# A change to a kernel

A Trainium2 kernel in raw Bass. Each change is traced through the code before it is run; then its result is given, and at the end why.

## The inputs

From the reference program:

~~~python
D_MODEL = 1024
BATCH = 1
SEQ = 512
DEPTH = 2
GRID_W = 64
CTX_LEN = 256
HEAD_DIM = 64
ROPE_THETA = 10000.0
EPS = 1e-6
Q_BLOCK = 128
A_Q_HEADS = 8
A_KV_HEADS = 2
A_WIDTH = A_Q_HEADS * HEAD_DIM
A_KV_WIDTH = A_KV_HEADS * HEAD_DIM
B_WIDTH = D_MODEL // 2
B_WINDOWS = (2, 4, 8, 16)
B_GROUPS = len(B_WINDOWS)
B_GROUP_W = B_WIDTH // B_GROUPS
EVEN_IN = A_WIDTH + 2 * A_KV_WIDTH + B_WIDTH
EVEN_MIX = A_WIDTH + B_WIDTH
C_Q_HEADS = 16
C_KV_HEADS = 4
C_WIDTH = C_Q_HEADS * HEAD_DIM
C_KV_WIDTH = C_KV_HEADS * HEAD_DIM
ODD_IN = C_WIDTH + 2 * C_KV_WIDTH
WINDOW = 128
N_SIDE = WINDOW // Q_BLOCK
BAND_BLOCKS = 2 * N_SIDE + 1
BAND_LEN = BAND_BLOCKS * Q_BLOCK
FFN_HIDDEN = int(math.ceil(8 * D_MODEL / 3 / 256)) * 256
N_EVEN = (DEPTH + 1) // 2
N_ODD = DEPTH // 2
NORM_EPS = 1e-6
A_HEADS = 8
A_NOPE = 64
A_ROPE = 32
A_KV_RANK = 128
A_V_DIM = 64
A_SCALE = (A_NOPE + A_ROPE) ** -0.5
IDX_HEADS = 8
IDX_DIM = 64
TOPK_MAX = 256
B_HEADS = 4
B_QK_DIM = 64
C_HEADS = 16
def setup_inputs(seed=0):
    out = dict(first_inputs(seed))
    for name, value in second_inputs(seed + 1).items():
        if name != "x":
            out[name + "_2"] = value
    return out
def setup_inputs(seed=0):
    import zlib
    import numpy as np
    out = dict(_drawn_inputs(seed))
    spreads = {}
    factors = {'g_pre_mix': 2.685,
     'we_q_gain': 8.0,
     'we_k_gain': 8.0,
     'wo_sink': 64.0,
     'norm_mix_2': 6.447,
     'norm_ffn_2': 6.014,
     'norm_final_2': 8.096,
     'ev_kv_gain_2': 8.0,
     'ev_lambda_2': 7.579,
     'ev_subln_2': 8.0,
     'od_cmp_pe_2': 4.639}
    for name, (base, spread) in spreads.items():
        noise = np.random.default_rng([zlib.crc32(name.encode()), seed]).standard_normal(out[name].shape)
        drawn = base * np.exp(spread * noise) if base else spread * noise
        out[name] = __import__('jax').numpy.asarray(drawn.astype(out[name].dtype))
    for name, factor in factors.items():
        out[name] = (out[name] * factor).astype(out[name].dtype)
    return out
~~~

## The kernel

This version passes the check below. Parts that the changes do not touch are left out, as marked.

~~~python
import math
from contextlib import ExitStack, contextmanager
import numpy as np
import concourse.bass as bass
from concourse import mybir
F32 = mybir.dt.float32
F32R = mybir.dt.float32r
BF16 = mybir.dt.bfloat16
ALU = mybir.AluOpType
ACT = mybir.ActivationFunctionType
AX = mybir.AxisListType
P = 128
D = 1024
DC = D // P
SEQ = 512
CTX = 256
TOK = SEQ + CTX
# ... lines 18 to 29 left out
X_ONLY = [(0, SEQ)]
X_CTX = [(0, SEQ), (SEQ, TOK)]
FFN_CHUNKS = [(0, 8), (8, 16), (16, 22)]
# ... lines 33 to 40 left out
    def __init__(self, eng, sem):
        self.eng, self.sem, self.n, self.i, self.per, self.base = eng, sem, 0, None, 0, 0
# ... lines 43 to 48 left out
    def link(self, ins):
        self.eng.wait_ge(self.sem, self.mark(ins))
# ... lines 51 to 65 left out
        self.sems = {}
# ... lines 67 to 90 left out
    def at(self, name, shape, dt, offset):
        return self.nc.alloc_sbuf_tensor_at(name, shape, dt, offset=self.base0 + offset)
# ... lines 93 to 95 left out
    def __init__(self, kit):
        self.kit = kit
        self.prev = self.next = None
        kit.stages.append(self)
    def sync(self, sp):
        pass
    def tensor(self, pe):
        pass
    def vector(self, dve, chain):
        pass
    def scalar(self, act, chain):
        pass
    def gpsimd(self, pool, chain):
        pass
# ... lines 110 to 117 left out
    def gpsimd(self, pool, chain):
        k = self.kit
        ahead = {"w_lo_ready": 2, "slab_mm": 2, "psum_free0": 1, "psum_free1": 1, "o_free": 2}
        for name in k.counted:
            pool.sem_inc(k.sems[name], 1 + ahead.get(name, 0))
class Pre:
    def __init__(self, kit, cols, shift, groups, hi, lo, twice=False):
        self.kit, self.cols, self.shift, self.groups, self.hi, self.lo, self.twice = kit, cols, shift, groups, hi, lo, twice
        self.T = groups[-1][1]
        self.shift_at = (SEQ, TOK + 2) if twice else (self.T,)
        self.b = {n: kit.reserve(n, c) for n, c in (("pre_hi", DC), ("pre_lo", DC), ("mean_ready", 1), ("r_ready", 1))}
# ... lines 129 to 139 left out
            dve.wait_ge(self.kit.sems["pre_hi"], self.b["pre_hi"] + 1)
            for at in self.shift_at:
                dve.tensor_tensor(self.lo[:, :, at:at + 2], src if n == 2 else src.to_broadcast([P, DC, 2]), self.hi[:, :, at:at + 2].bitcast(F32), ALU.subtract)
    def columns(self, t0, t1):
        return slice(t0 + 2, t1 + 2) if self.twice and t0 >= SEQ else slice(t0, t1)
    def act_hi(self, act, c, m=None):
        k = self.kit
        at = slice(c, c + 1) if isinstance(c, int) else bass.ds(c, 1)
        for j, (t0, t1) in enumerate(self.groups):
            ins = act.activation(self.hi[:, at, self.columns(t0, t1)], k.x[:, at, t0:t1], ACT.Identity, bias=0.0, scale=self.cols[:, j, at])
        ins.then_inc(k.sems["pre_hi"], 1)
    def dve_lo(self, dve, c):
        k = self.kit
        at = slice(c, c + 1) if isinstance(c, int) else bass.ds(c, 1)
        dve.wait_ge(k.sems["pre_hi"], c + (self.b["pre_hi"] + 1))
        for j, (t0, t1) in enumerate(self.groups):
            ins = dve.scalar_tensor_tensor(self.lo[:, at, self.columns(t0, t1)], k.x[:, at, t0:t1], self.cols[:, j, at], self.hi[:, at, self.columns(t0, t1)].bitcast(F32), ALU.mult, ALU.subtract)
        ins.then_inc(k.sems["pre_lo"], 1)
    def act_factor(self, act, chain):
        k, T = self.kit, self.T
        act.wait_ge(k.sems["mean_ready"], self.b["mean_ready"] + 1)
        inverse_root(act, chain, k, k.n_r[:, :T], flat(k.ps[:, 4:6])[:, :T]).then_inc(k.sems["r_ready"], 1)
class Modulation(Stage):
    TILES = 16
# ... lines 164 to 170 left out
        self.pre = Pre(kit, kit.scale_mix[:, 0], kit.shift_mix[:, 0], X_CTX, kit.h_hi, kit.h_lo)
    def sync(self, sp):
        k = self.kit
        def chunk(c):
            sp.dma_start(k.mod_ring[:, c], self.w[c]).then_inc(k.sems[f"mod_in{c}"], 16)
        for dst, src in self.cols_in:
            sp.dma_start(dst, src).then_inc(k.sems["cols_in"], 16)
        chunk(0)
        for dst, src in self.x_in:
# ... lines 180 to 182 left out
        for dst, src in self.consts_in:
# ... lines 184 to 187 left out
        for dst, src in self.rest_in:
# ... lines 189 to 195 left out
    def gpsimd(self, pool, chain):
        k = self.kit
        pool.memset(k.silu_c[:], 0.0).then_inc(k.sems["silu_0"], 1)
        self.next.first_low(pool)
# ... lines 200 to 256 left out
    part = ("shift_mix", "scale_mix", "gate_mix", "shift_ffn", "scale_ffn", "gate_ffn").index(name)
    gain = (None, 0, 1, None, 2, 3)[part]
    dst = (k.shift_mix, k.scale_mix, k.gate_mix, k.shift_ffn, k.scale_ffn, k.gate_ffn)[part]
# ... lines 260 to 269 left out
    def __init__(self, kit, w, first, count, per, groups, parts, gated=False):
        self.kit, self.w, self.first, self.per, self.groups, self.parts = kit, w, first, per, groups, parts
        self.turns, self.ops = count // per, per * len(groups)
        self.double = not gated
        self.b_done = kit.reserve("mrow_done", self.turns)
# ... lines 275 to 283 left out
        act.wait_ge(k.sems["mrow_done"], self.b_done + (m if not self.double else max(m - 1, 0) if isinstance(m, int) else m - 1))
# ... lines 285 to 300 left out
        dve.sem_inc(k.sems["mrow_done"], 1)
    def finish(self, dve, chain):
        k = self.kit
        at = slice(self.first, self.first + self.turns * self.per)
# ... lines 305 to 307 left out
        for l, name, groups in self.parts:
# ... lines 309 to 319 left out
def means(pe, k, bank, squares, T, start=True, stop=True):
    for g, (t0, t1) in enumerate(((0, SEQ), (SEQ, T))[:1 + (T > SEQ)]):
        ins = pe.matmul(k.ps[:, bank + g, 0:t1 - t0], k.ones[:], squares[:, t0:t1], start=start, stop=stop, skip_group_check=True)
    return ins
def inverse_root(act, chain, k, out, mean):
    chain.link(act.activation(out, mean, ACT.Ln, bias=k.eps[:, 0:1]))
    return act.activation(out, out, ACT.Exp, scale=-0.5)
class Gate(Stage):
    def __init__(self, kit, groups, cols, norm_cols, shift, hi, lo, twice=False):
        super().__init__(kit)
        self.groups, self.cols, self.T = groups, cols, groups[-1][1]
        kit.stages[-2].feed(self)
        self.b = {n: kit.reserve(n, c) for n, c in (("y_mean", 1), ("y_rstd", 1), ("gate_t", DC), ("gate_x", DC), ("sq_ready", DC), ("sq_used", DC - 1))}
        self.pre = Pre(kit, norm_cols, shift, groups, hi, lo, twice)
    def pe_squares(self, pe, c):
        k = self.kit
        pe.wait_ge(k.sems["sq_ready"], self.b["sq_ready"] + c + 1)
        means(pe, k, 4, k.n_sq[:, c % 2], self.T, c == 0, c == DC - 1).then_inc(k.sems["sq_used"] if c < DC - 1 else k.sems["mean_ready"], 1)
    def scalar(self, act, chain):
        k, T, b = self.kit, self.T, self.b
        act.wait_ge(k.sems["y_mean"], b["y_mean"] + 1)
        r = flat(k.ps[:, 6:8])[:, :T]
        inverse_root(act, chain, k, r, r).then_inc(k.sems["y_rstd"], 1)
        self.pre.act_shift(act, chain)
        for c in range(DC):
            act.wait_ge(k.sems["gate_x"], b["gate_x"] + c + 1)
# ... lines 346 to 348 left out
                act.wait_ge(k.sems["sq_used"], b["sq_used"] + c - 1)
            act.activation(k.n_sq[:, c % 2, :T], k.x[:, c, :T], ACT.Square, scale=D ** -0.5).then_inc(k.sems["sq_ready"], 1)
# ... lines 351 to 354 left out
        k, T, b = self.kit, self.T, self.b
        r = flat(k.ps[:, 6:8])
        dve.wait_ge(k.sems["y_rstd"], b["y_rstd"] + 1)
# ... lines 358 to 360 left out
            ins.then_inc(k.sems["gate_t"], 1)
# ... lines 362 to 365 left out
            dve.wait_ge(k.sems["gate_t"], b["gate_t"] + c + 1)
            dve.tensor_tensor(k.x[:, c, :T], k.x[:, c, :T], k.n_t[:, c % 2, :T], ALU.add).then_inc(k.sems["gate_x"], 1)
        self.pre.dve_lo(dve, DC - 1)
class Norm(Stage):
    def __init__(self, kit, src, cols, dst):
        super().__init__(kit)
        self.src, self.cols, self.dst, self.T = src, cols, dst, SEQ
        kit.stages[-2].feed(self)
        self.b = {n: kit.reserve(n, 1) for n in ("y_mean", "y_rstd")}
    def scalar(self, act, chain):
        k, r = self.kit, flat(self.kit.ps[:, 6:8])[:, :self.T]
        act.wait_ge(k.sems["y_mean"], self.b["y_mean"] + 1)
        inverse_root(act, chain, k, r, r).then_inc(k.sems["y_rstd"], 1)
    def vector(self, dve, chain):
        k, b, T = self.kit, self.b, self.T
        r = flat(k.ps[:, 6:8])
        dve.wait_ge(k.sems["y_rstd"], b["y_rstd"] + 1)
        for c in range(DC):
            dve.scalar_tensor_tensor(self.dst[:, c], self.src[:, c, 0:T], self.cols[:, 0, c:c + 1], r[:, 0:T], ALU.mult, ALU.mult)
class Linear(Stage):
    def __init__(self, kit, w, hi, lo, groups, mode, dst=None, segs=None, rows=None, norm=None, post=None, tiles=None, close=False, latent=()):
        super().__init__(kit)
        self.rows, self.norm, self.post = rows, norm, post
        self.step = 1 if close else 2
        self.few_rows = rows is not None and mode != "gated" and rows.turns < w.shape[0]
        self.order, self.beside, self.latent, self.to = tiles, None, latent, None
        self.feeds = False
        self.w, self.hi, self.lo, self.mode, self.dst = w, hi, lo, mode, dst
        self.tokens = groups
        self.M, self.KT, self.T = w.shape[0], w.shape[2] // P, groups[-1][1]
        self.shifted = norm is not None and norm.shift is not None
        self.halves = self.shifted and self.T == SEQ
        self.groups = [(0, SEQ // 2), (SEQ // 2, SEQ + 2)] if self.halves else ([(0, SEQ), (SEQ + 2, TOK + 4)] if norm.twice else [(0, SEQ), (SEQ, TOK + 2)]) if self.shifted else groups
        self.segs = segs or [(0, self.M, 1.0)]
        M = self.M
# ... lines 401 to 404 left out
        self.b_mm = kit.reserve("slab_mm", M)
# ... lines 406 to 416 left out
        self.beside = beside
        self.b_out = self.kit.reserve("tile_out", self.M)
    def main(self, s):
        k = self.kit
        return k.ps[:, 2 * s:2 * s + 2, 0:SEQ // 2] if self.halves else flat(k.ps[:, self.step * s:self.step * s + self.step])[:, :self.T]
    def like(self, ap):
        return ap[:, :self.T].rearrange("p (a b) -> p a b", a=2) if self.halves else ap[:, :self.T]
    def columns(self, m):
        return [(0, SEQ // 2), (SEQ // 2, SEQ + 2)] if m in self.latent else self.groups
    def shift_sums(self, s):
        return self.kit.ps[:, 2 * s + 1, SEQ // 2:SEQ // 2 + 2]
    def feed(self, to=None):
        self.feeds, self.to = True, to
        self.b_out, self.b_sq, self.b_sum = (self.kit.reserve(n, self.M - int(n == "sq_used" and to is not None)) for n in ("tile_out", "sq_ready", "sq_used"))
    def square(self, act, m, e):
        k, T = self.kit, self.T
        act.activation(k.f_sq[:, e % 2, :T].unsqueeze(1), self.tile(m), ACT.Square, scale=D ** -0.5).then_inc(k.sems["sq_ready"], 1)
    def tile(self, m):
        m = self.order[m] if self.order else m
        return self.dst[:, bass.ds(m, 1) if not isinstance(m, int) else slice(m, m + 1), :self.T]
    def slot(self, e):
        return (self.n0 + e) % 2
    def slabs(self, eng, body, m0=0, m1=None):
# ... lines 440 to 465 left out
    def high(self, act, m, i, e):
        k, s = self.kit, self.slot(e)
        act.wait_ge(k.sems[f"raw_in{s}"], self.turn(i, e) * 16 + 16)
        act.wait_ge(k.sems["slab_mm"], m + (self.b_mm - 1))
        act.activation(k.w_hi[:, s, 0:self.KT * P], k.w_raw[:, s, 0:self.KT * P], ACT.Copy).then_inc(k.sems["w_hi_ready"], 1)
# ... lines 471 to 473 left out
    def empty(self, eng, scale, m, e, last=False):
# ... lines 475 to 478 left out
        if self.norm:
            r = k.n_r[:, :T].unsqueeze(1)
            if self.latent and m in self.latent:
                tokens, two = X_ONLY, lambda ap: ap.rearrange("p (a b) -> p a b", a=2)
# ... lines 483 to 486 left out
            if self.shifted:
# ... lines 488 to 492 left out
                if self.beside:
                    ins.then_inc(k.sems["tile_out"], 1)
            elif self.beside:
                ins.then_inc(k.sems["tile_out"], 1)
                eng.wait_ge(k.sems["tile_out"], m + (self.b_out + 1))
                eng.sem_inc(k.sems[f"psum_free{s}"], 1)
            else:
                ins.then_inc(k.sems[f"psum_free{s}"], 1)
# ... lines 501 to 507 left out
        if not self.feeds:
            ins.then_inc(k.sems[f"psum_free{s}"], 1)
            return
        ins.then_inc(k.sems["tile_out"], 1)
        eng.wait_ge(k.sems["tile_out"], m + (self.b_out + 1))
        eng.sem_inc(k.sems[f"psum_free{s}"], 1)
# ... lines 514 to 517 left out
        eng.wait_ge(k.sems["sq_ready"], m + (self.b_sq + 1))
        eng.tensor_tensor(k.n_acc[:, :T], k.n_acc[:, :T], k.f_sq[:, e % 2, :T], ALU.add).then_inc(k.sems["sq_used"], 1)
        eng.wait_ge(k.sems["sq_used"], m + (self.b_sum + 1))
    def scalar(self, act, chain):
# ... lines 522 to 529 left out
        elif self.feeds:
            def split(m, e):
                act.wait_ge(k.sems["tile_out"], m + (self.b_out + 1))
# ... lines 533 to 543 left out
            for e in range(2):
# ... lines 545 to 547 left out
                if self.next:
                    self.next.high(act, e, 0, e)
                if isinstance(self.to, Gate) and e == 0:
                    self.to.next.high(act, 0, 0, 0)
            if self.post:
                self.post.act_factor(act, chain)
# ... lines 554 to 560 stand in the diff
                if self.beside:
                    self.beside.scalar(act, chain, m)
            self.slabs(act, body, 2)
            if self.beside:
                for m in range(self.M, self.M + 4):
                    self.beside.scalar(act, chain, m)
        if self.next:
            self.next.first_high(act)
    def gate(self, act, chain):
        k = self.kit
        pairs, T = self.M // 2, self.T
        act.preload_act_table_set("silu_and_others")
        def silu(p, i):
            act.wait_ge(k.sems["gate_in"], p + (self.b_gate + 1))
            for j, (t0, t1) in enumerate(self.tokens if self.shifted else [(0, T)]):
# ... lines 576 to 582 stand in the diff
                self.rows.load(act, i, i, 0)
            silu(i, i)
            self.high(act, i * 2 + 3, i, 3)
            self.high(act, i * 2 + 4, i, 4)
# ... lines 587 to 593 left out
    def low(self, pool, m, i, e):
        k, s = self.kit, self.slot(e)
        pool.wait_ge(k.sems["w_hi_ready"], m + (self.b_hi + 1))
        ins = pool.tensor_tensor(k.w_lo[:, s, 0:self.KT * P], k.w_raw[:, s, 0:self.KT * P], k.w_hi[:, s, 0:self.KT * P].bitcast(F32), ALU.subtract)
        ins.then_inc(k.sems["w_lo_ready"], 1)
    def first_low(self, pool):
        self.low(pool, 0, 0, 0)
        self.low(pool, 1, 0, 1)
    def gpsimd(self, pool, chain):
        if not self.prev:
            self.first_low(pool)
        def body(m, i, e):
            self.low(pool, m, i, e)
            if self.beside:
                self.beside.gpsimd(pool, m)
        self.slabs(pool, body, 2)
        if self.beside:
            for m in range(self.M, self.M + 2):
                self.beside.gpsimd(pool, m)
        if self.next:
# ... lines 614 to 644 stand in the diff
            means(pe, k, 6, k.n_acc, self.T, stop=False)
            pe.wait_ge(k.sems["sq_ready"], self.b_sq + self.M)
            means(pe, k, 6, k.f_sq[:, (self.M - 1) % 2], self.T, start=False).then_inc(k.sems["y_mean"], 1)
    def products(self, pe):
        k = self.kit
        def tile(m, i, e, parts=None, wait=lambda part, c: None):
            s = self.slot(e)
            pe.wait_ge(k.sems["w_hi_ready"], m + (self.b_hi + 1))
            pe.wait_ge(k.sems[f"psum_free{s}"], self.turn(i, e) + 2)
            parts = parts or [(part, c) for part in range(3) for c in range(self.KT)]
            for g, (t0, t1) in enumerate(self.columns(m) if self.latent else self.groups):
                low = g > 0
                for n, (part, c) in enumerate(parts):
                    w, h = ((k.w_hi, self.hi), (k.w_hi, self.lo), (k.w_lo, self.hi))[part]
                    if part == 2 and not low:
                        pe.wait_ge(k.sems["w_lo_ready"], m + (self.b_lo + 1))
                        low = True
# ... lines 662 to 665 left out
            ins.then_inc(k.sems["slab_mm"], 1)
# ... lines 667 to 671 left out
        a, K = self.prev, self.KT
        if isinstance(a, Split):
# ... lines 674 to 678 left out
            order = [c for c in range(K) if c not in a.chunks] + a.chunks
            tile(0, 0, 0, [(part, c) for part in (0, 2, 1) for c in order], wait)
            self.slabs(pe, tile, 1)
# ... lines 682 to 687 stand in the diff
                order += [hi_in(c), (0, 0, c), (0, 2, c), (1, 0, c), (1, 2, c)]
                if isinstance(a, Gate):
                    order.append(lambda c=c: a.pe_squares(pe, c))
                order += [lo_in(c), (0, 1, c), (1, 1, c)]
            self.two(pe, order)
            self.slabs(pe, tile, 2)
            return
        if a and a.post:
            def sums():
                pe.wait_ge(k.sems["sq_used"], a.b_sum + a.M)
                means(pe, k, 4, k.n_acc, self.T).then_inc(k.sems["mean_ready"], 1)
            first, last = range(K // 2), range(K // 2, K)
            order = [x for c in first for x in (hi_in(c), (0, 0, c), (0, 2, c), lo_in(c), (0, 1, c))]
# ... lines 701 to 706 left out
        if a and a.mode == "gated":
            made = lambda n: (lambda: pe.wait_ge(k.sems["act_ready"], a.b_act + n))
            order = [made(K - 1)] + [(0, part, c) for part in range(3) for c in range(K - 1)]
# ... lines 710 to 715 left out
    def vector(self, dve, chain):
        k, T = self.kit, self.T
        if self.norm:
            dve.wait_ge(k.sems["r_ready"], self.norm.b["r_ready"] + 1)
        if self.mode == "gated":
            r = self.like(k.n_r)
            gate, up = self.slot(0), self.slot(1)
            tokens = self.tokens if self.shifted else [(0, T)]
            with chain.loop(self.M // 2, 4 + (2 if self.shifted else 0)) as p:
                dve.wait_ge(k.sems["slab_mm"], p * 2 + (self.b_mm + 1))
# ... lines 726 to 728 left out
                dve.sem_inc(k.sems[f"psum_free{gate}"], 1)
                dve.sem_inc(k.sems["gate_in"], 1)
                dve.wait_ge(k.sems["slab_mm"], p * 2 + (self.b_mm + 2))
                if self.shifted:
                    chain.mark(dve.tensor_copy(k.b_col[:, 1, :], self.shift_sums(up)))
                    chain.link(dve.tensor_tensor(self.like(k.f_t), self.main(up), r, ALU.mult))
                    dve.sem_inc(k.sems[f"psum_free{up}"], 1)
# ... lines 736 to 739 left out
                else:
                    chain.link(dve.tensor_tensor(self.like(k.f_t), self.main(up), r, ALU.mult))
                    dve.sem_inc(k.sems[f"psum_free{up}"], 1)
# ... lines 743 to 747 left out
                dve.tensor_tensor(k.act_lo[:, at, :T], k.f_t[:, :T].unsqueeze(1), k.act_hi[:, at, :T].bitcast(F32), ALU.subtract).then_inc(k.sems["act_ready"], 1)
# ... lines 749 to 755 left out
        for m0, m1, scale in self.segs:
# ... lines 757 to 764 left out
            if self.to:
# ... lines 766 to 768 left out
                if self.rows and not self.few_rows:
                    self.rows.sums(dve, self.M - 1, self.M // 2 - 1, 1)
                continue
            self.slabs(dve, body, m0, m1)
        if self.beside:
            for m in range(self.M, self.M + 2):
# ... lines 775 to 780 stand in the diff
        self.t, self.m0, self.n, self.rot, self.table = t, m0, m1 - m0, rot, table
        self.hi, self.lo, self.lo0, self.T = hi, lo, lo0, T
        self.b_mm = kit.reserve("rot_mm", self.n)
# ... lines 784 to 787 left out
    def turns(self, eng, body, chain=None, per=0):
# ... lines 789 to 795 left out
    def at(self, m, first=None):
        first = self.m0 if first is None else first
        return bass.ds(m + first, 1) if not isinstance(m, int) else slice(first + m, first + m + 1)
# ... lines 799 to 801 left out
    def tensor(self, pe):
        k = self.kit
        def body(m, e):
            self.before(pe, "rot_sum", self.b_a, m, 2)
            pe.matmul(k.ps[:, e % 2, :], self.rot, self.t[:, self.at(m), 0:SEQ], start=True, stop=True).then_inc(k.sems["rot_mm"], 1)
        self.turns(pe, body)
    def gpsimd(self, pool, chain):
        k = self.kit
        def body(m, e):
            self.before(pool, "rot_sum", self.b_a, m, 2)
            pool.tensor_tensor(k.rot_c[:, e % 2, :].unsqueeze(1), self.t[:, self.at(m), 0:SEQ], self.table[:, 0, :].unsqueeze(1), ALU.mult).then_inc(k.sems["rot_cos"], 1)
        self.turns(pool, body)
    def scalar(self, act, chain):
# ... lines 815 to 817 left out
        def body(m, e):
# ... lines 819 to 822 left out
            act.activation(self.hi[:, self.at(m), 0:T], k.rot_q[:, e % 2, 0:T].unsqueeze(1), ACT.Copy).then_inc(k.sems["rot_hi"], 1)
        self.turns(act, body, chain if T > SEQ else None, 1)
    def vector(self, dve, chain):
        k, T = self.kit, self.T
        def low(m, e):
            dve.wait_ge(k.sems["rot_hi"], m + (self.b_h + 1))
            dve.tensor_tensor(self.lo[:, self.at(m, self.lo0), 0:T], k.rot_q[:, e % 2, 0:T].unsqueeze(1), self.hi[:, self.at(m), 0:T].bitcast(F32),
                              ALU.subtract).then_inc(k.sems["rot_done"], 1)
        def body(m, e):
            dve.wait_ge(k.sems["rot_mm"], m + (self.b_mm + 1))
# ... lines 833 to 835 left out
            if self.lo is None:
                dve.tensor_tensor(self.t[:, self.at(m), 0:SEQ], k.rot_s[:].unsqueeze(1), k.rot_c[:, e % 2, :].unsqueeze(1), ALU.add).then_inc(k.sems["rot_sum"], 1)
            else:
                self.before(dve, "rot_done", self.b_d, m, 2)
                dve.tensor_tensor(k.rot_q[:, e % 2, 0:SEQ], k.rot_s[:], k.rot_c[:, e % 2, :], ALU.add).then_inc(k.sems["rot_sum"], 1)
# ... lines 841 to 865 left out
    def at(self, s):
        for n, tile in enumerate(self.tiles):
            if tile["slab"] == s:
                return n
        return None
    def count(self, name, n):
        return self.kit.sems[name], self.b[name] + n
# ... lines 873 to 929 left out
    def __init__(self, kit, linear, rot, table, rot_c, tiles, first_v, v_tok):
        super().__init__(kit, linear, rot, table, rot_c, tiles)
        self.first_v, self.v_tok = first_v, v_tok
        self.b_turned, self.b_tok = kit.reserve("v_turned", 4), kit.reserve("v_tok_in", 4)
# ... lines 934 to 1177 left out
    def gpsimd(self, pool, m):
        pass
    def vector(self, dve, chain, m):
        pass
# ... lines 1182 to 1200 left out
    def count(self, name, n):
        return self.kit.sems[name], self.b[name] + n
    def rest(self):
        return self.kit.sems["rest_in"], 16 * len(self.first.rest_in)
    def tile(self, n):
        return self.linear.tile(n)[:, 0, :]
    def at(self, n):
        return self.linear.order[n]
# ... lines 1209 to 1342 left out
    def tile(self, m):
        return self.linear.tile(m)[:, 0, :]
# ... lines 1345 to 1424 left out
    def gpsimd(self, pool, m):
        if m == 2:
            pool.wait_ge(self.kit.sems["side_in"], self.loaded)
        super().gpsimd(pool, m)
# ... lines 1429 to 1742 left out
    def count(self, name, n):
        return self.kit.sems[name], self.b[name] + n
    def slot(self, p):
        return self.kit.ps[:, 2 * (p % 2):2 * (p % 2) + 2, 0:(p % QT + 1) * P]
# ... lines 1747 to 1848 left out
    def gpsimd(self, pool, chain):
        if not self.adds:
            return
        for b in range(self.B):
            pool.wait_ge(*self.count("part_ready", b + 1))
            self.adds(pool, b).then_inc(self.kit.sems["part_used"], 1)
class PadKeys(Stage):
    def __init__(self, kit, jobs):
        super().__init__(kit)
        self.jobs = jobs
    def scalar(self, act, chain):
        for dst, hi, lo in self.jobs:
            for a, b in ((0, 0), (1, 1), (0, 1)):
                act.activation(dst[64 * b:64 * b + 64, a, 0, :], hi[64 * a:64 * a + 64], ACT.Copy)
    def vector(self, dve, chain):
        for dst, hi, lo in self.jobs:
            for a, b in ((0, 0), (1, 1), (0, 1)):
                dve.tensor_copy(dst[64 * b:64 * b + 64, a, 1, :], lo[64 * a:64 * a + 64])
    def gpsimd(self, pool, chain):
        for dst, hi, lo in self.jobs:
            for part, src in enumerate((hi, lo)):
                pool.tensor_copy(dst[0:64, 1, part, :], src[64:128])
# ... lines 1871 to 1878 left out
    def scalar(self, act, chain):
        for dst, src in self.loads:
            act.dma_start(dst, src).then_inc(self.kit.sems["side_in"], 16)
        if self.wait:
            act.wait_ge(self.kit.sems["side_in"], self.b + 16 * len(self.loads))
class Scale(Stage):
    def __init__(self, kit, steps):
        super().__init__(kit)
        self.steps = steps
    def vector(self, dve, chain):
        self.steps(dve, chain)
# ... lines 1890 to 1959 left out
def window_means(k, u, loads):
    def part(pool, chain, g, n):
# ... lines 1962 to 1970 left out
        src, step, at = 0, 1, 0
        while step < w:
# ... lines 1973 to 1975 left out
            src, step, at = dst, step * 2, at + 1
# ... lines 1977 to 1980 left out
class Split(Stage):
# ... lines 1982 to 1998 left out
    def gpsimd(self, pool, chain):
        if self.next:
            self.next.first_low(pool)
    def vector(self, dve, chain):
        k, S = self.kit, self.kit.sems
        for n, (src, hi, lo) in enumerate(self.tiles):
            dve.wait_ge(S["split_hi"], self.b + n + 1)
            dve.tensor_tensor(lo, k.split_t[:, n % 2, :] if self.in_place else src, hi.bitcast(F32), ALU.subtract).then_inc(S["split_lo"], 1)
class Store(Stage):
    def __init__(self, kit, out, src):
        super().__init__(kit)
        self.out, self.src = out, src
        kit.sem("stored")
    def scalar(self, act, chain):
        act.dma_start(self.out, self.src).then_inc(self.kit.sems["stored"], 16)
        act.wait_ge(self.kit.sems["stored"], 16)
class Step(Stage):
    def __init__(self, kit, act_part):
        super().__init__(kit)
        self.act_part = act_part
    def scalar(self, act, chain):
        self.act_part(act, chain)
def memory(kit):
    H, A, Y, TMP, W, C = 24576, 73984, 123136, 147712, 160000, 184576
# ... lines 2023 to 2035 left out
    k.f_sq = at("f_sq", [P, 2, TOK], F32, TMP)
    k.n_acc = at("n_acc", [P, TOK], F32, TMP + 6144)
    k.w_raw = at("w_raw", [P, 2, KMAX * P], F32, W)
    k.w_hi = at("w_hi", [P, 2, KMAX * P], F32R, W + 8192)
    k.w_lo = at("w_lo", [P, 2, KMAX * P], F32R, W + 16384)
# ... lines 2041 to 2048 stand in the diff
    k.pt6 = at("pt6", [P, 2, 2, 6, 256], F32, H + 6144)
    k.pt4 = at("pt4", [P, 2, 2, 4, 256], F32, H + 6144)
# ... lines 2051 to 2148 left out
def split_out(k, h, chunk, cols, scale=None):
    T, (h_hi, h_lo) = cols, h
    s = scale if scale is not None else 1.0
    def high(act, psum):
        return act.activation(h_hi[:, chunk, T[0]:T[1]], psum, ACT.Copy, scale=s)
    def low(dve, psum):
        hi = h_hi[:, chunk, T[0]:T[1]].bitcast(F32)
        if scale is None:
            return dve.tensor_tensor(h_lo[:, chunk, T[0]:T[1]], psum, hi, ALU.subtract)
        return dve.scalar_tensor_tensor(h_lo[:, chunk, T[0]:T[1]], psum, scale, hi, ALU.mult, ALU.subtract)
    return high, low
def plan(k, d):
# ... lines 2161 to 2165 left out
    rest = [
        (k.c_x[:], d["c_x"]), (k.c_c[:], d["c_c"]), (k.masks_f[:], d["masks"]),
        (k.gains2[:], d["gains2"]), (k.table[:, 0], d["table_axial"]), (k.rot_a[:], d["rot_a"]), (k.rot_b[:], d["rot_b"]),
        (k.block2[:], d["block2"]), (k.cmp_valid[:], d["cmp_valid"]),
        (k.qk_gain[:, 0:2], d["qk_gain"]), (k.pool_scale[:], d["pool_scale"]), (k.sink[:], d["sink"]),
        (k.kv_gain[:], d["kv_gain"]), (k.subln[:, 0:1], d["subln"]), (k.lam[:], d["lam"]), (k.pe[:], d["pe"]), (k.w2[:], d["w2"])]
# ... lines 2172 to 2183 stand in the diff
        return [(a, 2 * n + i, i, True) for i in range(2) for a in range(2)]
    def queries(hi, lo, tile, lo_tile, col0=0, width=256):
        def of(j, n):
            c = slice(col0 + width * n, col0 + width * n + width)
            return hi[:, ds(j, tile), c], lo[:, ds(j, lo_tile), c]
# ... lines 2189 to 2196 left out
    def pair_pv(v, terms, pt, units):
        def pv(pe, o, j, n):
            made = [lambda i=i, a=a: pe.matmul(o[64 * a:64 * a + 64, 256 + i * P:256 + (i + 1) * P],
# ... lines 2200 to 2216 left out
    def v_batches(src, dst, tiles, col):
        made = []
# ... lines 2219 to 2240 left out
    def pool_job(g):
# ... lines 2242 to 2244 left out
        high, low = split_out(k, (k.h_hi, k.h_lo), 4 + g, (0, TOK), k.pool_scale[:, g:g + 1])
# ... lines 2246 to 2285 left out
               None, no_marks, times_spread(lambda j, n, grp=grp: k.o_t1[:, ds(j, 4 * grp), 256 * n:256 * n + 256]), k.pt6, spread=True, sink=sinks,
               queries=queries(k.qkv_hi, k.lo_1, 4 * grp, 4 * grp), meanwhile=second_keys if grp == 0 else None)
# ... lines 2288 to 2297 stand in the diff
    LatentBeside(k, ev_in, k.rot_b[:], k.table[:, 0], k.rot_c2,
                 [{"slab": s} for s in (0, 2, 3, 4, 5)] + [{"slab": s, **small_rope} for s in (7, 12, 13)]
# ... lines 2300 to 2320 left out
    def latent_out(dve, o, b):
        first = 4 + 4 * turns2[b // 2][0] + 2 * turns2[b // 2][1]
# ... lines 2323 to 2351 left out
    pre = Pre(k, k.gains2[:, 2], None, X_ONLY, *k.hb)
# ... lines 2353 to 2367 left out
    def gated(dve, chain, rinv, probs, turn, qi):
        kind, grp, j = turns3[turn]
        first = (8 * grp + j) * 3 + kind + 1
# ... lines 2371 to 2390 left out
    pre = Pre(k, k.gains2[:, 3], None, X_ONLY, *k.hb)
# ... lines 2392 to 2395 left out
def uv_job(k, c, w_in):
# ... lines 2397 to 2401 left out
    high, low = split_out(k, k.ha, c, (0, SEQ))
    return mms, lambda dve, chain, ps: low(dve, ps[:, 0, :]), lambda act, ps: high(act, ps[:, 0, :])
def build(nc, d):
    with ExitStack() as ctx:
# ... lines 2406 to 2422 left out
        def _(sp):
# ... lines 2424 to 2426 left out
        def _(pe):
# ... lines 2428 to 2431 left out
        def _(act):
# ... lines 2433 to 2437 left out
        def _(dve):
# ... lines 2439 to 2443 left out
        def _(pool):
# ... lines 2445 to 2448 left out
def slabs(w, cols=None, rows=None):
# ... lines 2450 to 2455 left out
def columns(v):
    v = v.reshape(v.shape[:-1] + (v.shape[-1] // P, P))
    return np.ascontiguousarray(np.moveaxis(v, -1, 0))
# ... lines 2459 to 2569 left out
~~~

## The check

Each version is built for the chip and then run in the instruction-level simulator with its race detector on. The run must end, and the outputs must be finite and agree with the reference within bounds. A version can fail by a data race, a semaphore race, a deadlock, NaN or inf, wrong values, a read of memory that it has not written, or a refusal by the build. The simulator fills memory that was never written with NaN and refuses most reads of bytes that still belong to an earlier tile.

## Change 1, to the kernel above

~~~diff
--- before.py
+++ after.py
@@ -554,7 +554,7 @@
             return
         else:
             def body(m, i, e):
-                if not (isinstance(self.prev, Gate) and isinstance(m, int) and m == 2):
+                if not (isinstance(self.prev, (Gate, SecondPart)) and isinstance(m, int) and m == 2):
                     self.high(act, m, i, e)
                 if rows:
                     rows.load(act, m, i + 1, e)
@@ -576,7 +576,7 @@
                 ins = act.activation(k.f_s[:, t0:t1], k.f_s[:, t0:t1], ACT.Silu, bias=k.b_col[:, 0, j:j + 1] if self.shifted else 0.0)
             chain.link(ins)
             act.sem_inc(k.sems["silu_ready"], 1)
-        if not isinstance(self.prev, Gate):
+        if not isinstance(self.prev, (Gate, SecondPart)):
             self.high(act, 2, 0, 2)
         with chain.loop(pairs - 2, 1) as i:
             if self.rows:
@@ -614,31 +614,42 @@
             self.next.first_low(pool)
         if isinstance(self.to, Gate):
             self.to.next.first_low(pool)
-    def two(self, pe, order):
-        k, left, begun, low = self.kit, [sum(1 for x in order if isinstance(x, tuple) and x[0] == e) for e in range(2)], set(), set()
-        for step in order:
+    def two(self, pe, order, groups=None):
+        k, begun, low = self.kit, set(), set()
+        one_bank = groups is not None and len(self.groups) == 1
+        groups = groups or self.groups
+        steps = [x if not isinstance(x, tuple) or len(x) == 4 else [x + (g,) for g in range(len(groups))] for x in order]
+        steps = [y for x in steps for y in (x if isinstance(x, list) else [x])]
+        left = {}
+        for x in steps:
+            if isinstance(x, tuple):
+                for key in (x[0], (x[0], x[3])):
+                    left[key] = left.get(key, 0) + 1
+        for step in steps:
             if not isinstance(step, tuple):
                 step()
                 continue
-            e, part, c = step
-            s = self.slot(e)
+            e, part, c, g = step
+            s, (t0, t1) = self.slot(e), groups[g]
             if e not in begun:
                 pe.wait_ge(k.sems["w_hi_ready"], e + (self.b_hi + 1))
                 pe.wait_ge(k.sems[f"psum_free{s}"], self.turn(0, e) + 2)
+                begun.add(e)
             if part == 2 and e not in low:
                 pe.wait_ge(k.sems["w_lo_ready"], e + (self.b_lo + 1))
                 low.add(e)
-            left[e] -= 1
+            for key in (e, (e, g)):
+                left[key] -= 1
             w, h = ((k.w_hi, self.hi), (k.w_hi, self.lo), (k.w_lo, self.hi))[part]
-            for g, (t0, t1) in enumerate(self.groups):
-                ins = pe.matmul(k.ps[:, self.step * s + g, 0:t1 - t0], w[:, s, c * P:(c + 1) * P], h[:, c, t0:t1], start=(e not in begun), stop=(left[e] == 0))
-            begun.add(e)
+            out = k.ps[:, self.step * s, t0:t1] if one_bank else k.ps[:, self.step * s + g, 0:t1 - t0]
+            ins = pe.matmul(out, w[:, s, c * P:(c + 1) * P], h[:, c, t0:t1], start=((e, g) not in begun), stop=(left[e, g] == 0))
+            begun.add((e, g))
             if left[e] == 0:
                 ins.then_inc(k.sems["slab_mm"], 1)
     def tensor(self, pe):
         k = self.kit
         self.products(pe)
-        if self.to:
+        if self.to and not isinstance(self.to, SecondPart):
             pe.wait_ge(k.sems["sq_used"], self.b_sum + self.M - 1)
             if self.rows:
                 pe.wait_ge(k.sems["mrow_done"], self.rows.b_done + self.rows.turns)
@@ -682,6 +693,22 @@
             return
         hi_in = lambda c: (lambda: pe.wait_ge(k.sems["pre_hi"], self.norm.b["pre_hi"] + c + 1))
         lo_in = lambda c: (lambda: pe.wait_ge(k.sems["pre_lo"], self.norm.b["pre_lo"] + c + 1))
+        if isinstance(a, SecondPart):
+            order = []
+            for p in range(2):
+                for c in range(K):
+                    at = p * DC + c
+                    order += [hi_in(at), (0, 0, c, p), (0, 2, c, p), (1, 0, c, p), (1, 2, c, p)]
+                    if p == 1:
+                        order.append(lambda c=c: a.pe_squares(pe, 1, c))
+                    order += [lo_in(at), (0, 1, c, p), (1, 1, c, p)]
+                    if p == 0 and c == 1:
+                        order.append(lambda: a.pe_sums(pe, 1))
+                    if p == 0 and c >= DC - a.LAG - 1:
+                        order.append(lambda c=c: a.pe_squares(pe, 0, c))
+            self.two(pe, order, self.groups if len(self.groups) == 2 else [(0, SEQ // 2), (SEQ // 2, SEQ)])
+            self.slabs(pe, tile, 2)
+            return
         if isinstance(a, (Modulation, Gate)):
             order = []
             for c in range(K):
@@ -775,6 +802,155 @@
                 self.beside.vector(dve, chain, m)
         if self.rows and not self.few_rows:
             self.rows.finish(dve, chain)
+class HalfPre(Pre):
+    def __init__(self, kit, cols, shift, groups, hi, lo, parts, twice=False):
+        self.kit, self.cols, self.shift, self.groups, self.hi, self.lo, self.twice = kit, cols, shift, groups, hi, lo, twice
+        self.T, self.parts = groups[-1][1], parts
+        self.shift_at = (SEQ, TOK + 2) if twice else (self.T,)
+        self.b = {n: kit.reserve(n, c) for n, c in (("pre_hi", 2 * DC), ("pre_lo", 2 * DC), ("r_ready", 1))}
+    def of(self, p):
+        return (p if len(self.groups) == 2 else 0), self.parts[p]
+    def part_hi(self, act, p, c):
+        k, (j, (t0, t1)) = self.kit, self.of(p)
+        act.activation(self.hi[:, c:c + 1, self.columns(t0, t1)], k.x[:, c:c + 1, t0:t1], ACT.Identity, bias=0.0, scale=self.cols[:, j, c:c + 1]).then_inc(k.sems["pre_hi"], 1)
+    def part_lo(self, dve, p, c):
+        k, (j, (t0, t1)) = self.kit, self.of(p)
+        dve.wait_ge(k.sems["pre_hi"], self.b["pre_hi"] + p * DC + c + 1)
+        cols = self.columns(t0, t1)
+        dve.scalar_tensor_tensor(self.lo[:, c:c + 1, cols], k.x[:, c:c + 1, t0:t1], self.cols[:, j, c:c + 1], self.hi[:, c:c + 1, cols].bitcast(F32),
+                                 ALU.mult, ALU.subtract).then_inc(k.sems["pre_lo"], 1)
+    def dve_shift(self, dve):
+        if self.shift is not None:
+            dve.wait_ge(self.kit.sems["pre_hi"], self.b["pre_hi"] + DC + 1)
+        super().dve_shift(dve)
+class SecondPart(Linear):
+    LAG = 3
+    def __init__(self, kit, w, hi, lo, first, end, mode, dst, groups, cols, norm_cols, shift, next_hi, next_lo, twice=False):
+        n = first.T
+        super().__init__(kit, w, hi, lo, [(n, end)], mode, dst)
+        self.first, self.parts, self.gate_cols, self.T = first, ((0, n), (n, end)), cols, end - n
+        first.feed(self)
+        self.b_out, self.b_sq, self.b_sum = (kit.reserve(name, self.M - int(name == "sq_used")) for name in ("tile_out", "sq_ready", "sq_used"))
+        self.b = {name: kit.reserve(name, c) for name, c in (("y_mean", 2), ("y_rstd", 2), ("gate_t", 2 * DC), ("gate_x", 2 * DC), ("gate_sq", 2 * DC), ("gate_sum", 2 * DC))}
+        self.pre = HalfPre(kit, norm_cols, shift, groups, next_hi, next_lo, self.parts, twice)
+        self.beside = self.Steps(self)
+    class Steps:
+        def __init__(self, stage):
+            self.stage, self.made = stage, set()
+        def tensor(self, pe, m):
+            if m not in self.made:
+                self.made.add(m)
+                self.stage.side(pe, m)
+    def count(self, name, n):
+        return self.kit.sems[name], self.b[name] + n
+    def tile(self, m):
+        return self.dst[:, m:m + 1, self.parts[1][0]:self.parts[1][1]]
+    def factor(self, p):
+        return self.kit.ps[:, 6 + p, 0:self.parts[p][1] - self.parts[p][0]]
+    def pe_sums(self, pe, p):
+        k, of, t = self.kit, (self.first, self)[p], slice(*self.parts[p])
+        pe.wait_ge(k.sems["sq_used"], of.b_sum + of.M - 1)
+        if of.rows:
+            pe.wait_ge(k.sems["mrow_done"], of.rows.b_done + of.rows.turns)
+        pe.matmul(self.factor(p), k.ones[:], k.n_acc[:, t], start=True, stop=False, skip_group_check=True)
+        pe.wait_ge(k.sems["sq_ready"], of.b_sq + of.M)
+        pe.matmul(self.factor(p), k.ones[:], k.f_sq[:, (of.M - 1) % 2, t], start=False, stop=True, skip_group_check=True).then_inc(k.sems["y_mean"], 1)
+    def pe_squares(self, pe, p, c):
+        k, (t0, t1) = self.kit, self.parts[p]
+        pe.wait_ge(*self.count("gate_sq", p * DC + c + 1))
+        pe.matmul(k.ps[:, 4 + p, 0:t1 - t0], k.ones[:], k.n_sq[:, c % 2, t0:t1], start=(c == 0), stop=(c == DC - 1), skip_group_check=True).then_inc(k.sems["gate_sum"], 1)
+    def side(self, pe, m):
+        if m == 1:
+            self.pe_sums(pe, 0)
+        if self.LAG + 1 <= m < self.M:
+            self.pe_squares(pe, 0, m - self.LAG - 1)
+    def tensor(self, pe):
+        self.products(pe)
+    def gpsimd(self, pool, chain):
+        for m in range(2, self.M):
+            self.low(pool, m, 0, m)
+        self.next.first_low(pool)
+    def scalar(self, act, chain):
+        k, S = self.kit, self.kit.sems
+        def root(p):
+            act.wait_ge(*self.count("y_mean", p + 1))
+            inverse_root(act, chain, k, self.factor(p), self.factor(p)).then_inc(S["y_rstd"], 1)
+        def square(p, c):
+            t0, t1 = self.parts[p]
+            if p * DC + c >= 2:
+                act.wait_ge(*self.count("gate_sum", p * DC + c - 1))
+            act.activation(k.n_sq[:, c % 2, t0:t1], k.x[:, c, t0:t1], ACT.Square, scale=D ** -0.5).then_inc(S["gate_sq"], 1)
+        def chunk(p, c):
+            act.wait_ge(*self.count("gate_x", p * DC + c + 1))
+            self.pre.part_hi(act, p, c)
+            square(p, c)
+        def log(p):
+            t0, t1 = self.parts[p]
+            act.wait_ge(*self.count("gate_sum", (p + 1) * DC))
+            chain.link(act.activation(k.n_r[:, t0:t1], k.ps[:, 4 + p, 0:t1 - t0], ACT.Ln, bias=k.eps[:, 0:1]))
+        for m in range(self.M):
+            t0, t1 = self.parts[1]
+            act.wait_ge(S["tile_out"], self.b_out + m + 1)
+            act.activation(k.f_sq[:, m % 2, t0:t1].unsqueeze(1), self.tile(m), ACT.Square, scale=D ** -0.5).then_inc(S["sq_ready"], 1)
+            if m + 2 < self.M:
+                self.high(act, m + 2, (m + 2) // 2, m % 2)
+            else:
+                e = m + 2 - self.M
+                self.next.high(act, e, 0, e)
+            if m == self.LAG - 1:
+                root(0)
+            if m >= self.LAG:
+                chunk(0, m - self.LAG)
+        chunk(0, DC - self.LAG)
+        root(1)
+        act.preload_act_table_set("natural_log")
+        for c in range(DC - self.LAG + 1, DC):
+            chunk(0, c)
+        self.pre.act_shift(act, chain)
+        for c in range(DC - 1):
+            chunk(1, c)
+        log(0)
+        act.wait_ge(*self.count("gate_x", 2 * DC))
+        square(1, DC - 1)
+        self.pre.part_hi(act, 1, DC - 1)
+        log(1)
+        act.activation(k.n_r[:, 0:t1], k.n_r[:, 0:t1], ACT.Exp, scale=-0.5).then_inc(S["r_ready"], 1)
+        self.next.high(act, 2, 0, 2)
+    def vector(self, dve, chain):
+        k, S = self.kit, self.kit.sems
+        t0, t1 = self.parts[1]
+        chain.link(dve.memset(k.n_acc[:, t0:t1], 0.0))
+        def chunk(p, c):
+            (j, (a, b)), at = self.pre.of(p), p * DC + c
+            if c == 0:
+                dve.wait_ge(*self.count("y_rstd", p + 1))
+            dve.scalar_tensor_tensor(k.n_t[:, c % 2, a:b], k.y[:, c, a:b], self.gate_cols[:, j, c:c + 1], self.factor(p), ALU.mult, ALU.mult).then_inc(S["gate_t"], 1)
+            if p == 1 and c == 1:
+                self.pre.dve_shift(dve)
+            if at >= 1:
+                self.pre.part_lo(dve, (at - 1) // DC, (at - 1) % DC)
+            dve.wait_ge(*self.count("gate_t", at + 1))
+            dve.tensor_tensor(k.x[:, c, a:b], k.x[:, c, a:b], k.n_t[:, c % 2, a:b], ALU.add).then_inc(S["gate_x"], 1)
+        for m in range(self.M):
+            s = self.slot(m % 2)
+            dve.wait_ge(S["slab_mm"], self.b_mm + m + 1)
+            dst, src = self.tile(m), self.main(s).unsqueeze(1)
+            ins = dve.tensor_tensor(dst, src, dst, ALU.add) if self.mode == "add" else dve.tensor_copy(dst, src)
+            ins.then_inc(S["tile_out"], 1)
+            dve.wait_ge(S["tile_out"], self.b_out + m + 1)
+            dve.sem_inc(S[f"psum_free{s}"], 1)
+            if m >= self.LAG:
+                chunk(0, m - self.LAG)
+            if m < self.M - 1:
+                if m >= 1:
+                    dve.wait_ge(S["sq_used"], self.b_sum + m)
+                dve.wait_ge(S["sq_ready"], self.b_sq + m + 1)
+                dve.tensor_tensor(k.n_acc[:, t0:t1], k.n_acc[:, t0:t1], k.f_sq[:, m % 2, t0:t1], ALU.add).then_inc(S["sq_used"], 1)
+        for c in range(DC - self.LAG, DC):
+            chunk(0, c)
+        for c in range(DC):
+            chunk(1, c)
+        self.pre.part_lo(dve, 1, DC - 1)
 class Rope(Stage):
     def __init__(self, kit, t, m0, m1, rot, table, hi=None, lo=None, lo0=0, T=SEQ):
         super().__init__(kit)
@@ -2041,8 +2217,8 @@
     k.final = at("final", [P, DC, SEQ], F32, Y)
     k.mod_ring = at("mod_ring", [P, DC, Modulation.TILES * P], F32, H)
     k.x_sq = at("x_sq", [P, 2, TOK], F32, Y)
-    k.n_sq = at("n_sq", [P, 2, TOK], F32, A)
-    k.n_t = at("n_t", [P, 2, TOK], F32, A + 6144)
+    k.n_sq = at("n_sq", [P, 2, TOK], F32, A + 18432)
+    k.n_t = at("n_t", [P, 2, TOK], F32, A + 43008)
     k.qkv, k.qkv_hi = at("qkv", [P, 12, TOK], F32, A), at("qkv_hi", [P, 12, TOK], F32R, A)
     k.qkv2, k.qkv2_hi = at("qkv2", [P, 26, SEQ], F32, A), at("qkv2_hi", [P, 26, SEQ], F32R, A)
     k.probs = at("probs", [P, 2, TOK], F32, H)
@@ -2172,12 +2348,17 @@
     first = Modulation(k, d["w_mod"], [(k.c_cols[:], d["c_cols"])], [(k.x[:, :, 0:SEQ], d["x"]), (k.x[:, :, SEQ:TOK], d["ctx"])], consts, rest, (k.masks[:], k.masks_f[:]))
     def rows(first, count, per, groups, parts, gated=False):
         return ModRows(k, d["w_mod_rows"], first, count, per, groups, parts, gated)
-    def ffn(l, groups, h, norm, beside={}, post=None):
+    def halved(w, hi, lo, n, end, mode, groups, *gate, rows=None, twice=False):
+        first = Linear(k, w, hi, lo, [(0, n)], mode, k.y, rows=rows)
+        return SecondPart(k, w, hi, lo, first, end, mode, k.y, groups, *gate, twice=twice)
+    def ffn(l, groups, h, norm, beside={}, post=None, halves=None):
         for c, (c0, c1) in enumerate(FFN_CHUNKS):
             Linear(k, d[f"ffn_in{l}_{c}"], *h, groups, "gated", norm=norm, rows=rows(*beside["in", c], gated=True) if ("in", c) in beside else None)
             out_rows = rows(*beside["out", c]) if ("out", c) in beside else None
             if l >= 2:
                 Linear(k, d[f"ffn_out{l}_{c}"], k.act_hi, k.act_lo, groups, "add", k.x, post=post if c == len(FFN_CHUNKS) - 1 else None)
+            elif halves and c == len(FFN_CHUNKS) - 1:
+                return halves(d[f"ffn_out{l}_{c}"])
             else:
                 Linear(k, d[f"ffn_out{l}_{c}"], k.act_hi, k.act_lo, groups, "copy" if c == 0 else "add", k.y, rows=out_rows)
     def four(n):
@@ -2288,10 +2469,9 @@
     Load(k, [(k.table[:, 0], d["table64"]), (k.table[:, 1], d["table32"])], wait=False)
     latent_in = k.side_in
     Split(k, [(k.o_t1[:, m, :], *in_h(m, SEQ)) for m in range(8)], chunks=range(8))
-    Linear(k, d["wo_out"], k.h_hi, k.h_lo, X_ONLY, "copy", k.y)
-    g = Gate(k, X_ONLY, k.gate_mix[:, 1], k.scale_ffn[:, 1], k.shift_ffn[:, 1, 0:1], k.h_hi, k.h_lo)
-    ffn(1, X_ONLY, (k.h_hi, k.h_lo), g.pre)
-    g = Gate(k, X_ONLY, k.gate_ffn[:, 1], k.gains2[:, 0], None, *k.ha)
+    g = halved(d["wo_out"], k.h_hi, k.h_lo, SEQ // 2, SEQ, "copy", X_ONLY, k.gate_mix[:, 1], k.scale_ffn[:, 1], k.shift_ffn[:, 1, 0:1], k.h_hi, k.h_lo)
+    g = ffn(1, X_ONLY, (k.h_hi, k.h_lo), g.pre,
+            halves=lambda w: halved(w, k.act_hi, k.act_lo, SEQ // 2, SEQ, "add", X_ONLY, k.gate_ffn[:, 1], k.gains2[:, 0], None, *k.ha))
     ev_in = Linear(k, d["ev_in"], *k.ha, X_ONLY, "copy", k.qkv2,
                    [(0, 1, HD ** -0.5), (1, 2, 8 ** -0.5), (2, 7, 1.0), (7, 8, A_SCALE), (8, 18, 1.0), (18, 22, HD ** -0.5), (22, 26, 1.0)], norm=g.pre, tiles=EV_TILES, close=True)
     small_rope = {"rot": k.rot_a[:], "table": k.table[:, 1]}
~~~

### Trace

1. Hunks in order.
 - `body` and `gate`: the skip of `high(2)` now also covers `prev` being `SecondPart`.
 - `two`: steps may carry a group index, there are start/stop flags per (e, g), and a `one_bank` output form.
 - `tensor`: the tail means are skipped when `to` is a `SecondPart`.
 - `products`: a new order for `a` a `SecondPart`.
 - New classes `HalfPre` and `SecondPart`: banks 4 to 7, semaphores `gate_sq` and `gate_sum`, doubled counts on `pre_hi`, `pre_lo`, `gate_t`, `gate_x`, `y_mean`, `y_rstd`.
 - `memory`: `n_sq` moves to A+18432, `n_t` to A+43008.
 - `plan`: `wo_out` and the last `ffn_out1` chunk become two token halves, 0:256 and 256:512.

2. Space of the moved tiles. `n_sq` covers A+18432..24576 and `n_t` A+43008..49152; A+49152 = 123136 = Y, so both fit. If `act_hi` and `act_lo` are 8 chunks of 3072 bytes at A and A+24576 (their lines are left out), these are chunks 6 and 7 of each. The last FFN chunk is (16, 22), K=6, so the matmuls that run beside the gate read chunks 0..5. In the `wo_out` case the operands are `h_hi`/`h_lo`. For `ev_in`, `qkv2` is written by DVE after its own `n_t` reads, and after `slab_mm`, which PE reaches after its `n_sq` reads.

3. `two` for old callers. A length-3 tuple becomes one step per group, in the same inner order as before. `begun.add(e)` only guards the waits, and start now uses (e, g), so each group's bank starts once. `left[e]` reaches 0 on the last group of the last step, so `slab_mm` is incremented once. Unchanged for Gate.

4. Does `one_bank` lose partial sums? `ev_in` has `close=True`, step 1, so slot s is bank s, with columns 0:256 then 256:512. The PSUM page of the Trainium skill says a starting matmul clears the written-bits of the whole bank, not its data. Group 1's start comes at p=1, c=0. By then every (e, 0) step has been issued, since p is the outer loop, and no later matmul accumulates into group 0. Its data stays.
 The gated FFN has groups (0,256), (256,514) in banks 2s and 2s+1, so it takes the ordinary form.

5. Second half, PE against the side work. `pe_sums(0)` comes at m=1 and `pe_squares(0, m-4)` at m=4..7, so c=0..3; the next stage does c=4..7 (`c >= DC - a.LAG - 1`). Each c occurs once. The call site of `beside.tensor` is left out; `made` guards repeats.
 ACT: `root(0)` at m=2 needs `y_mean` from m=1. `chunk(0,0)` at m=3 needs `gate_x` 1, which DVE gives at its m=3 after `y_rstd`. At m=7 `square(0,4)` needs `gate_sum` 3, squares 0..2, done by side m=6. `chunk(0,5)` needs `gate_sum` 4, side m=7. No cycle.

6. Handover to the next stage. ACT runs `root(1)` before `chunk(0,6)`; it waits for `pe_sums(1)`, placed after c=1. PE needs `pre_lo` 2 before it, from `part_lo(0,1)` at DVE `chunk(0,2)`, long issued. `next.high` 0 and 1 were done at m=6, 7, waiting for tiles 6 and 7 only.
 `square(0,6)` needs `gate_sum` 5, i.e. `pe_squares(0,4)`, behind `lo_in(4)`: `part_lo(0,4)` is in DVE `chunk(0,5)`, whose `pre_hi` 5 is met at m=7. `lo_in(7)` is met in DVE `chunk(1,0)`, behind `y_rstd` 2, which `root(1)` gave. Open so far: the tail.

7. Tail. `square(1,7)` needs `gate_sum` 14, `pe_squares(1,5)`, behind `lo_in(12)`, from DVE `chunk(1,5)`. `log(1)` needs 16, behind `hi_in(15)`, which ACT has just issued, and `lo_in(14)`, from DVE `chunk(1,7)` with `pre_hi` 15. `next.high(2)` needs the next tile 0, behind `lo_in(15)`, the final `part_lo(1, DC-1)`. It completes, and the skip in `body`/`gate` keeps `high(2)` from running twice.

8. Does part 0 overwrite operands still being read? In `wo_out`, `part_hi(0,c)` writes `h_hi[:, c, 0:256]` while PE reads columns 256:512. The first half's matmuls precede `pe_sums(0)` on PE, and `y_mean`, `y_rstd`, `gate_x` carry that order. Part 1's write follows `pe_sums(1)`, after every second-half product. `act_shift` writes columns 512:514, which no second-half product reads.

9. Shift columns. Group 1 of the gated FFN reads 256:514. `act_shift` precedes `chunk(1,0)` on ACT's FIFO, and PE waits for `pre_hi` 9. The low shift is written at DVE `chunk(1,1)` after `pre_hi` 9 and before `part_lo(1,0)`, which gives `pre_lo` 9. PE's `lo_in(8)` closes it. ACT's `chunk(1,0)` needs `gate_x` 9, already incremented, so `dve_shift` does not block.

10. `f_sq` reuse. ACT at m writes slot m%2 with no `sq_used` wait of its own. DVE at m-1 waits `sq_used >= b_sum + m-1` (for m=7: 6, adds 0..5), before it issues tile m, whose `tile_out` ACT waits for. So add m-2 is complete. `pe_sums(0)` reads slot 1 columns 0:256 while ACT writes 256:512: disjoint. The `n_acc` columns 256:512 are zeroed by the linked memset. `n_sq` slots wait for `gate_sum` at-1, which covers matmul at-2. `n_t` reuse passes through the `pre_hi` wait of `part_lo`.

11. PSUM neighbours. Products use banks 0 and 2, or 0..3 in the gated stage, squares 4+p, factors 6+p. DVE reads bank 6 while PE writes 7; `log(0)` reads 4 while PE writes 5. Each in-place root is bracketed by `y_mean` and `y_rstd`. Each DVE gate op has a single PSUM tensor. `ev_in` slot 1 uses bank 1, which the half-width slots left unused.

12. Counts. `feed` reserves the first half's `tile_out`, `sq_ready` and `sq_used` before the second half's. `sq_used` gains 7 in the second half, and 7 are reserved. `pre_hi` and `pre_lo` gain 16. `y_mean` and `y_rstd` gain 2, `r_ready` 1. `high(m+2, (m+2)//2, m%2)` keeps m = 2i+e, and `low` uses only the slot. `t1` in the last Exp is 512; both Ln results are linked before it. The linking of `prev`/`next` and the inside of `slabs` are left out.

13. Weighing. No printed line yields a fault. The riskiest access is the in-place write of `h_hi[:, c, 0:256]` beside the second-half products, closed by disjoint columns and `wait_ge(*self.count("gate_x", ...))`. Next is the shared bank of `ev_in`, closed by the outer p loop. What remains is in unseen lines: stage linking, how `beside` unrolls, the table-set name. The forecast is a pass.

Verdict before the run: it passes the check (chance of passing: 82 in 100).

### Result

The version passed the check. It also gave the right result on a Trainium2 chip.

## Why change 1 passed

A near version deadlocked:

~~~text
DeadlockException: Deadlock detected!
simulate(): machine quiescent with 8 timeline(s) still parked — deadlock:
  Core 0: ACT waits for PE, PE waits for ACT.
  The program has branches, so an instruction said to be still to come may never run.
  Core 0: ACT is stuck at I-14950 (Activation, kernel.py:325): mean_ready (Sem127) is 5 and must be >= 7. PE I-9292 (Matmult, kernel.py:322) would add 1, but comes 503 instructions after I-8676, where PE is stuck; 1 more instruction would add to it.
[cut]
~~~

From that version to this one:

~~~diff
--- before.py
+++ after.py
@@ -805,8 +805,8 @@
 class HalfPre(Pre):
     def __init__(self, kit, cols, shift, groups, hi, lo, parts, twice=False):
-        super().__init__(kit, cols, shift, groups, hi, lo, twice)
-        self.parts = parts
-        for n in ("pre_hi", "pre_lo"):
-            kit.reserve(n, DC)
+        self.kit, self.cols, self.shift, self.groups, self.hi, self.lo, self.twice = kit, cols, shift, groups, hi, lo, twice
+        self.T, self.parts = groups[-1][1], parts
+        self.shift_at = (SEQ, TOK + 2) if twice else (self.T,)
+        self.b = {n: kit.reserve(n, c) for n, c in (("pre_hi", 2 * DC), ("pre_lo", 2 * DC), ("r_ready", 1))}
     def of(self, p):
         return (p if len(self.groups) == 2 else 0), self.parts[p]
@@ -885,8 +885,8 @@
             self.pre.part_hi(act, p, c)
             square(p, c)
-        def norm(p):
+        def log(p):
             t0, t1 = self.parts[p]
             act.wait_ge(*self.count("gate_sum", (p + 1) * DC))
-            return inverse_root(act, chain, k, k.n_r[:, t0:t1], k.ps[:, 4 + p, 0:t1 - t0])
+            chain.link(act.activation(k.n_r[:, t0:t1], k.ps[:, 4 + p, 0:t1 - t0], ACT.Ln, bias=k.eps[:, 0:1]))
         for m in range(self.M):
             t0, t1 = self.parts[1]
@@ -904,4 +904,5 @@
         chunk(0, DC - self.LAG)
         root(1)
+        act.preload_act_table_set("natural_log")
         for c in range(DC - self.LAG + 1, DC):
             chunk(0, c)
@@ -909,9 +910,10 @@
         for c in range(DC - 1):
             chunk(1, c)
-        norm(0)
+        log(0)
         act.wait_ge(*self.count("gate_x", 2 * DC))
         square(1, DC - 1)
         self.pre.part_hi(act, 1, DC - 1)
-        norm(1).then_inc(S["r_ready"], 1)
+        log(1)
+        act.activation(k.n_r[:, 0:t1], k.n_r[:, 0:t1], ACT.Exp, scale=-0.5).then_inc(S["r_ready"], 1)
         self.next.high(act, 2, 0, 2)
     def vector(self, dve, chain):
~~~

The most fragile place is the semaphore accounting. `kit.reserve` moves the base of every later wait on that semaphore, so each reserved count that such a wait builds on must be matched by real increments.

The new stages never touch `mean_ready`. `pe_squares` increments `gate_sum` and `log` waits on `gate_sum`. `HalfPre.__init__` therefore builds its own `self.b` with `pre_hi` and `pre_lo` at `2 * DC` and `r_ready` at 1, and leaves `mean_ready` out.

The near version called `super().__init__`, whose dictionary holds `("mean_ready", 1)`. The plan makes two `SecondPart` stages, one for `wo_out` and one for the last `ffn_out1` chunk, so two counts were reserved that nothing adds. The message matches: `mean_ready` "is 5 and must be >= 7", short by exactly 2. The stuck ACT activation is likely the Ln in a later `act_factor`, behind its `mean_ready` wait. PE is itself parked, and its next increment comes 503 instructions further on.

Its `pre_hi` and `pre_lo` totals were already right: DC from the parent plus DC more. The `norm` to `log` rewrite and the table preload keep the same `gate_sum` waits and do not explain the message. The deciding rule, reservations equal increments on a semaphore whose later waits build on them, comes from the code; the message confirms it.

The trace in hindsight. The step that bears on the outcome is 12, which recounts `sq_used` (7), `pre_hi` and `pre_lo` (16), `y_mean` and `y_rstd` (2) and `r_ready` (1), all correct. It never says that `mean_ready` must gain nothing, the point where the near version broke, nor balances `gate_sum` at 16 per stage. Steps 5 to 7 follow the new wait chain to its end, and the pass bears them out in the simulator.



Step 2 rests on the left-out lines of `act_hi` and `act_lo`, step 5 on the call site of `beside.tensor`, step 9 on the body of `act_shift`, and step 12 leaves stage linking and `slabs` open. The passing run settles those doubts for this build.

To carry over. When a stage subclasses another that reserves semaphore counts, compare every inherited reservation with the increments the new stage really issues, including semaphores it no longer uses: a surplus shows only at a later stage's wait.
